# A change to a kernel

A Trainium2 kernel in raw Bass. Each change is traced through the code before it is run; then its result is given, and at the end why.

## The inputs

From the reference program:

~~~python
D_MODEL = 1024
BATCH = 1
SEQ = 256
DEPTH = 4
N_MIXERS = 3
N_CONV_LAYERS = (DEPTH + 2) // 3
N_LRU_LAYERS = (DEPTH + 1) // 3
N_MLA_LAYERS = DEPTH // 3
CONV_WIDTH = 3
LRU_WIDTH = 1280
LRU_BLOCKS = 10
LRU_BLOCK_W = LRU_WIDTH // LRU_BLOCKS
LRU_CONV_WIDTH = 4
LRU_C = 8.0
MLA_HEADS = 8
Q_LORA_RANK = 384
KV_LORA_RANK = 256
QK_NOPE_DIM = 128
QK_ROPE_DIM = 64
V_HEAD_DIM = 128
ROPE_THETA = 10000.0
Q_BLOCK = 128
D_FF = ((8 * D_MODEL // 3 + 255) // 256) * 256
NORM_EPS = 1e-6
DEPTH_2 = 2
GRID_W = 64
CTX_LEN = 256
N_MIXERS_2 = 2
N_ATT_LAYERS = (DEPTH_2 + 1) // 2
N_MLSTM_LAYERS = DEPTH_2 // 2
ATT_HEADS = 8
ATT_KV_HEADS = 2
ATT_GROUP = ATT_HEADS // ATT_KV_HEADS
ATT_HEAD_DIM = D_MODEL // ATT_HEADS
ROPE_PAIRS_PER_AXIS = ATT_HEAD_DIM // 4
MLSTM_HEADS = 4
MLSTM_V_DIM = D_MODEL // MLSTM_HEADS
MLSTM_QK_DIM = MLSTM_V_DIM // 2
MLSTM_CONV_W = 3
MLSTM_CHUNK = 64
D_FF_2 = 2816
N_MOD = 9
DEEPNORM_ALPHA = (2.0 * DEPTH_2) ** 0.25
LN_EPS = 1e-5
RMS_EPS = 1e-6
def setup_inputs(seed=0):
    out = dict(first_inputs(seed))
    for name, value in second_inputs(seed + 1).items():
        if name != "x":
            out[name + "_2"] = value
    return out
def setup_inputs(seed=0):
    import zlib
    import numpy as np
    out = dict(_drawn_inputs(seed))
    spreads = {}
    factors = {'lru_conv_b': 8.0,
     'lru_gate_a_b': 8.0,
     'lru_gate_x_b': 8.0,
     'mla_q_norm': 8.0,
     'mla_kv_norm': 8.0,
     'mla_qn_norm': 8.0,
     'mla_qr_norm': 8.0,
     'mla_kn_norm': 8.0,
     'mla_kr_norm': 8.0,
     'ctx_2': 5.026,
     'ada_b_2': 6.459,
     'att_q_gain_2': 25.854,
     'att_k_gain_2': 26.404,
     'ml_conv_w_2': 2.725,
     'ml_conv_b_2': 64.0,
     'ml_norm_g_2': 47.738}
    for name, (base, spread) in spreads.items():
        noise = np.random.default_rng([zlib.crc32(name.encode()), seed]).standard_normal(out[name].shape)
        drawn = base * np.exp(spread * noise) if base else spread * noise
        out[name] = __import__('jax').numpy.asarray(drawn.astype(out[name].dtype))
    for name, factor in factors.items():
        out[name] = (out[name] * factor).astype(out[name].dtype)
    return out
~~~

## The kernel

This version passes the check below. Parts that the changes do not touch are left out, as marked.

~~~python
from contextlib import ExitStack
import math
import numpy as np
import concourse.bass as bass
from concourse import mybir
P = 128
D = 1024
T = 256
T2 = 2 * T
KD = D // P
FF = 2816
KF = FF // P
# ... lines 13 to 15 left out
HEADS, ROPE, NOPE = 8, 64, 128
Q_RANK, KV_RANK = 384, 256
N_MOD = 9
# ... lines 19 to 23 left out
AHEAD = 3
FIRST_SPLITS = (2, 4, 6)
BANKS = 4
MOD_WIDTH = 512
MOD_GROUPS = DEPTH_2 * N_MOD * D // MOD_WIDTH
MOD_BODIES = MOD_GROUPS // DEPTH
MOD_SLOTS = 4
MOD_AFTER = {0: (0, 1), 1: (2,), 2: (3,), 3: ()}
# ... lines 32 to 58 left out
N_ML_CONST = 3 * P
class Product:
    def __init__(self, name, outs, ktiles, width, weights, row=0, cuts=None, per_chunk=1, cols=None,
                 readers=None, mods=None):
        self.name, self.outs, self.ktiles, self.width = name, outs, ktiles, width
        self.weights, self.row = weights, row
# ... lines 65 to 68 left out
        self.mods = mods
# ... lines 70 to 127 left out
class Tally:
    def __init__(self, engine, sem):
        self.engine, self.sem, self.n, self.i, self.per = engine, sem, 0, None, 0
    def at(self, n):
        return n if self.i is None else n + self.i * self.per
    def did(self, ins, by=1):
        ins.then_inc(self.sem, by)
        self.n += by
        return self.n
    def expect(self, by=1):
        self.n += by
        self.engine.wait_ge(self.sem, self.at(self.n))
        return self.n
    def need(self, n):
        if n > 0:
            self.engine.wait_ge(self.sem, self.at(n))
    def skip(self, n=1):
        self.n += n
    def link(self, ins):
        self.need(self.did(ins))
# ... lines 148 to 152 left out
def build_blocks(nc, dram, out):
    stages = plan()
    first_out, first_chunk, o, c = [], [], 0, 0
# ... lines 156 to 195 left out
    with ctx:
        def sem(name):
            return ctx.enter_context(nc.semaphore(name))
        place = [nc.sbuf_base + (-nc.sbuf_base) % 32]
        def sb(name, shape, dt=F32, at=None):
            where = place if at is None else at
            t = nc.alloc_sbuf_tensor_at(name, shape, dt, offset=where[0])
            size = 4
            for x in shape[1:]:
                size *= x
            where[0] += size + (-size) % 32
            assert where[0] <= nc.sbuf_usable_end, (name, where[0], nc.sbuf_usable_end)
            return t
# ... lines 209 to 217 left out
        mod_rows = silu[0:4, :, T:T2]
# ... lines 219 to 230 left out
        at = [region]
# ... lines 232 to 234 left out
        at = [region]
# ... lines 236 to 240 left out
        at = [region]
# ... lines 242 to 251 left out
        at = [region]
# ... lines 253 to 270 left out
        at = [region]
# ... lines 272 to 278 left out
        at = after_mla
# ... lines 280 to 284 left out
        at = [region]
        ml_const = sb("ml_const", [P, N_ML_CONST], F32, at)
        ml_pad = sb("ml_pad", [P, 2, T + 2], F32, at)
        ml_cv = sb("ml_cv", [P, 2, 2, T], F32, at)
        ml_q = sb("ml_q", [P, 4, T], F32, at)
        ml_k = sb("ml_k", [P, 4, T2], F32, at)
        ml_vt = sb("ml_vt", [P, 4, D], F32, at)
        ml_og = sb("ml_og", [P, KD, T], F32, at)
# ... lines 293 to 305 stand in the diff
        lo_split = sem("lo_split")
        part_used = sem("part_used")
        out_ready = sem("out_ready")
        read_dve = sem("read_dve")
        read_act = sem("read_act")
        operand_ready = sem("operand_ready")
        dve_step = sem("dve_step")
# ... lines 313 to 316 left out
        mod_landed = [sem(f"mod_landed_{i}") for i in range(MOD_SLOTS)]
        mod_hi_split = sem("mod_hi_split")
        mod_lo_split = sem("mod_lo_split")
        mod_used = sem("mod_used")
        mod_rows_copied = sem("mod_rows_copied")
# ... lines 322 to 329 left out
        pe_ready = sem("pe_ready")
# ... lines 331 to 334 left out
        probs_ready = sem("probs_ready")
        probs_scaled = sem("probs_scaled")
        transposed = sem("transposed")
        turned = sem("turned")
# ... lines 339 to 344 stand in the diff
        stored = sem("stored")
        def const(name, n=None, rows=P):
            a = CONST_AT[name]
            return cst[0:rows, a:a + (n or CONST_SIZES[name])]
        def param(name, i=0, rows=P):
            a = PARAM_AT[name] + i
            return par[0:rows, a:a + 1]
        ones = const("ones")
# ... lines 353 to 356 left out
        def mla_norms():
            sel = [ma_const[0:32, P * n:P * n + P] for n in range(5)]
            one = [const("ident", rows=32)[:, r:r + 1].to_broadcast([32, P]) for r in range(16)]
            return ([(ma_q[:, h, :], h, False, param("qn_norm"), one[h]) for h in range(8)]
                    + [(ma_k[:, h, :], 8 + h, False, param("kn_norm"), one[8 + h]) for h in range(8)]
                    + [(ma_q[:, 8 + n, :], 16 + 2 * n, True, param("qr_norm"), sel[n]) for n in range(4)]
                    + [(ma_k[:, 8, :], 24, True, param("kr_norm"), sel[4])])
        def gqa_norms():
            one = [const("ident", rows=32)[:, r:r + 1].to_broadcast([32, P]) for r in range(16)]
# ... lines 366 to 369 left out
        def mla_units():
            units = []
            for h in range(HEADS):
                half = slice(64 * (h % 2), 64 * (h % 2) + 64)
                for i in range(2):
                    rows, keys = slice(i * P, i * P + P), (i + 1) * P
# ... lines 376 to 379 left out
        def gqa_units():
            units = []
            for h in range(HEADS):
                for i in range(4):
                    keys = slice(0, T2) if i < 2 else slice(T, T2)
                    units.append(([(ga_q[:, h, i * P:i * P + P], ga_k[:, h // 4, keys])],
# ... lines 386 to 396 left out
                groups.append(([(ga_vt[:, 2 + kt, v], kt, 0) for kt in range(2)],
                               x_hi[:, h, T:T2], x_lo[:, h, T:T2]))
            return groups
        def lat_keys(direction):
# ... lines 401 to 409 stand in the diff
            def small(dst, src):
                sp.dma_start(dst, src).then_inc(inputs_landed, 16)
            def load(k, j, i, iterations, per):
                s = stages[k]
                c = first_chunk[k] + j
# ... lines 415 to 419 left out
                if s.per_chunk > 1:
                    row, a = s.row + j, 0
                    step = per
                else:
                    row, a = s.row + tiles[0][0], tiles[0][1] * P
                    step = 4
                n = len(tiles) * P
                src = dram[s.weights][row if i is None else row + i * step, :, a:a + n]
                sp.dma_start(raw[:, c % SLOTS, 0:n], src).then_inc(landed[c % SLOTS], 16)
# ... lines 429 to 431 left out
            for k, s in enumerate(stages):
                start, count, per = bodies(k)
# ... lines 434 to 448 left out
        def _(pool):
# ... lines 450 to 453 left out
            pool.dma_start(ma_pos[:], dram["positions"].to_broadcast([P, T])).then_inc(consts_landed, 16)
# ... lines 455 to 457 left out
            pool.dma_start(ml_const[:], dram["ml_consts"]).then_inc(consts_landed, 16)
        @block.tensor
        def _(pe):
# ... lines 461 to 511 left out
            def modulation(g, o, i):
                for j in MOD_AFTER[o]:
                    n = MOD_SLOTS * g + j + 1
                    pe.wait_ge(mod_lo_split, n if i is None else n + i * MOD_SLOTS)
# ... lines 516 to 521 left out
                    m.then_inc(mod_used, 1)
                if o == 3:
                    pe.wait_ge(mod_rows_copied, g + 1 if i is None else g + 1 + i)
# ... lines 525 to 587 left out
            def attention(units, groups):
                u0, g0 = cnt["u"], cnt["g"]
                def scores(u):
                    parts, keys, _ = units[u]
                    if u >= 2:
                        pe.wait_ge(probs_ready, u0 + u - 1)
                    for n, (q, kx) in enumerate(parts):
                        m = pe.matmul(ps[:, 4 + u % 2, 0:keys], q, kx, start=(n == 0), stop=(n == len(parts) - 1))
                    m.then_inc(scores_ready, 1)
                def turn(u):
                    keys = units[u][1]
# ... lines 599 to 605 left out
                def values(g):
                    pe.wait_ge(turned, u0 + 2 * g + 2)
                    if g >= 2:
                        pe.wait_ge(operand_ready, opnd.n + g - 1)
                    parts = groups[g][0]
                    for n, (v, kt, a) in enumerate(parts):
                        m = pe.matmul(ps[:, g % 2, a:T], v, so_pt[:, g % 2, kt, a:T], start=(n == 0),
                                      stop=(n == len(parts) - 1), skip_group_check=True)
                    m.then_inc(pv_done, 1)
                scores(0)
                for u in range(len(units)):
                    if u + 1 < len(units):
                        scores(u + 1)
                    if u % 2 == 0 and u >= 2:
                        values(u // 2 - 1)
                    turn(u)
                values(len(groups) - 1)
                cnt["u"] += len(units)
                cnt["g"] += len(groups)
            def mlstm():
                from_dve.expect()
                for t in range(4):
# ... lines 628 to 657 stand in the diff
                for h in range(4):
                    from_act.expect()
                    for v in range(2):
                        m = pe.matmul(ps[:, 4 + h, 0:T], ones, ml_sq(h, v), start=(v == 0),
                                      stop=(v == 1))
                    mine.did(m)
            pe.wait_ge(inputs_landed, 48)
            for k, s in enumerate(stages):
                if s.mods == 0:
                    from_dve.expect()
                opnd.n = operands_before[k] + FRESH[s.name]
                if s.name == "mla_uq":
# ... lines 670 to 696 left out
        def _(dve):
            step = Tally(dve, dve_step)
# ... lines 699 to 703 left out
            to_pe, from_pe = Tally(dve, dve_ready), Tally(dve, pe_ready)
            to_act, from_act = Tally(dve, for_act), Tally(dve, for_dve)
            head_sq, head_sq_used = Tally(dve, head_squares), Tally(dve, head_squares_used)
            region_done = Tally(dve, region_free)
            tallies = dict(step=step, opnd=opnd, silus=silus)
            link = step.link
            cnt = dict(u=0, g=0)
            split_to = [0]
            tt, ts, stt = dve.tensor_tensor, dve.tensor_scalar, dve.scalar_tensor_tensor
            def split(c, i=None, iterations=1, per=0):
                k, j = owner[c]
                n = len(stages[k].tiles_of(j)) * P
                slot = c % SLOTS
                dve.wait_ge(hi_split, linear(lambda x: x + 1, c, per, i, iterations))
                tt(w_lo[:, slot, 0:n], raw[:, slot, 0:n], w_hi[:, slot, 0:n].bitcast(F32),
                   ALU.subtract).then_inc(lo_split, 1)
            def split_ahead(k, o):
                last = min(first_chunk[k] + stages[k].chunk_of(o)[-1] + AHEAD, n_chunks - 1)
                while split_to[0] <= last:
# ... lines 723 to 732 stand in the diff
                       ALU.subtract).then_inc(mod_lo_split, 1)
            def arrived(k, o, i=None, iterations=1):
                g = first_out[k] + o
                dve.wait_ge(out_ready, linear(lambda x: x + 1, g, 4, i, iterations))
                s = stages[k]
# ... lines 738 to 742 left out
            def next_operand(o, gain, first=False):
                from_act.expect()
                opnd.did(stt(x_lo[:, o, 0:T], res[:, o, 0:T], gain, x_hi[:, o, 0:T].bitcast(F32),
                             ALU.mult, ALU.subtract))
                from_act.expect()
                if o == 0:
                    ins = dve.tensor_copy(acc[:, 0:T], silu[:, 0, 0:T])
                else:
                    ins = tt(acc[:, 0:T], acc[:, 0:T], silu[:, o % 2, 0:T], ALU.add)
# ... lines 752 to 774 left out
            def read_out(k, o, layer, i=None, iterations=1):
# ... lines 776 to 849 left out
                elif name == "att_in":
                    dst = ga_q[:, o, :] if o < 8 else ga_k[:, o - 8, :] if o < 10 else ga_v[:, o - 10, :]
                    done_with(dve.tensor_copy(dst, bank))
                elif name == "ml_in":
                    if o == 0:
                        link(ts(ml_row[:, 0, :], bank[0:64, :], param("ml_bias_i", rows=64), None, ALU.add))
                        done_with(dve.tensor_copy(ml_row[:, 1, :], bank[64:P, :]))
                        link(ts(ml_row[:, 1, :], ml_row[:, 1, :], param("ml_bias_f", rows=64), None, ALU.add))
                    elif o < 9:
                        taps = [param("ml_conv_w", (o - 1) * 3 + j) for j in range(3)]
                        if o >= 3:
                            from_act.expect()
                        if o < 5:
                            done_with(dve.tensor_copy(ml_pad[:, 0, 1:T + 1], bank))
                            conv(ml_cv[:, o % 2, 0, :], lambda j: ml_pad[:, 0, j:j + T], taps, T,
                                 bias=param("ml_conv_b", o - 1), last=to_act.did)
                        else:
                            done_with(dve.tensor_copy(ml_pad[:, :, 1:T + 1], bank.rearrange("p (a t) -> p a t", a=2)))
                            conv(ml_cv[:, o % 2, :, :], lambda j: ml_pad[:, :, j:j + T], taps, T2,
# ... lines 869 to 874 stand in the diff
                s = stages[k]
                bank = arrived(k, o)
                w = s.width
                hs = halves(w)
                for a, b, v in hs:
                    gate = mod[:, layer, (2 + 3 * pos) * KD + o, v:v + 1]
                    ins = ts(prod[:, a:b], bank[:, a:b], gate, None, ALU.mult)
                    if b == w:
                        bank_read(k, o, ins)
                    else:
                        step.did(ins)
                link(stt(res[:, o, 0:w], res[:, o, 0:w], ALPHA, prod[:, 0:w], ALU.mult, ALU.add))
                if o == 0:
                    link(dve.tensor_copy(acc[:, 0:w], res[:, o, 0:w]))
                else:
                    ins = tt(acc[:, 0:w], acc[:, 0:w], res[:, o, 0:w], ALU.add)
# ... lines 891 to 893 left out
            def modulated(o, layer, pos, width):
                if o >= 2:
                    opnd.need(opnd.n - 1)
                for a, b, v in halves(width):
                    shift = mod[:, layer, 3 * pos * KD + o, v:v + 1]
                    scale = mod[:, layer, (3 * pos + 1) * KD + o, v:v + 1]
# ... lines 900 to 922 left out
            def log_sigmoid(x, t, n):
                link(stt(t[0], x, -1.0, x, ALU.mult, ALU.max))
                to_act.did(ts(t[0], t[0], -1.0, None, ALU.mult))
                from_act.expect()
                to_act.did(ts(t[2], t[1], 1.0, None, ALU.add))
                from_act.expect()
                link(stt(t[1], t[2], -1.0, t[1], ALU.add, ALU.subtract))
                link(dve.reciprocal(t[2], t[2]))
                link(tt(t[1], t[1], t[2], ALU.mult))
                link(tt(t[0], t[0], t[1], ALU.subtract))
                link(stt(x, x, 0.0, t[0], ALU.min, ALU.subtract))
# ... lines 934 to 969 left out
            def attention(units, groups, scale, masked):
                u0, g0 = cnt["u"], cnt["g"]
                def maximum(u):
                    keys, mask = units[u][1], units[u][2]
                    m = so_m[:, u % 2, :]
                    dve.wait_ge(scores_ready, u0 + u + 1)
                    src = ps[:, 4 + u % 2, 0:keys]
                    if u >= 2:
                        dve.wait_ge(probs_ready, u0 + u - 1)
                    if masked:
                        link(stt(so_s[:, u % 2, 0:keys], src, scale, mask, ALU.mult, ALU.add))
                        dve.tensor_reduce(m[:, 0:1], so_s[:, u % 2, 0:keys], AX.X, ALU.max,
                                          negate=True).then_inc(max_ready, 1)
                    else:
                        link(dve.tensor_reduce(m[:, 1:2], src, AX.X, ALU.max, negate=True))
                        ts(m[:, 0:1], m[:, 1:2], scale, None, ALU.mult).then_inc(max_ready, 1)
                def normalise(u):
                    keys = units[u][1]
                    dve.wait_ge(probs_ready, u0 + u + 1)
                    link(dve.reciprocal(so_m[:, u % 2, 3:4], so_m[:, u % 2, 2:3]))
                    p = so_p[:, u % 2, 0:keys]
                    ts(p, p, so_m[:, u % 2, 3:4], None, ALU.mult).then_inc(probs_scaled, 1)
# ... lines 992 to 997 left out
                        maximum(u + 1)
                    if u % 2 == 1 and u >= 3:
                        result(u // 2 - 1)
                    normalise(u)
# ... lines 1002 to 1014 stand in the diff
                        first = initial
                        for a in (T, 0):
                            d, s_, one = dst[rows, a:a + T], src[rows, a:a + T], r[3][rows, a:a + T]
                            if rev:
                                d, s_, one = d[:, ::-1], s_[:, ::-1], one[:, ::-1]
                            link(dve.tensor_tensor_scan(d, one, s_, first, ALU.mult, op))
                            end = a if rev else a + T - 1
                            first = dst[rows, end:end + 1]
                scan(r[4], r[1], 0.0, ALU.add)
                to_pe.did(tt(r[2], r[0], r[4], ALU.subtract))
# ... lines 1025 to 1069 stand in the diff
                    for v in range(2):
                        x = ml_h[:, 2 * h + v, :]
                        ins = tt(x, x, ml_den[:, 0, :], ALU.subtract)
                        (to_act.did if v else step.did)(ins)
                    to_act.need(to_act.n)
                from_pe.skip(4)
                for h in range(4):
                    from_act.expect()
                    link(dve.reciprocal(ml_q[:, h, :], ml_q[:, h, :]))
                    for v in range(2):
                        n = 2 * h + v
                        x = ml_h[:, n, :]
                        link(tt(x, x, ml_q[:, h, :], ALU.mult))
                        link(stt(x, x, param("ml_norm_g", n), ml_og[:, n, :], ALU.mult, ALU.mult))
                        to_operand(x_hi[:, n, 0:T], x_lo[:, n, 0:T], x)
            def run(k, layer, pos):
                s = stages[k]
                count = sum(bodies(k, AHEAD)[:2]) if s.name in ("ffn_in", "ffn_in_2") else 0
                if s.mods is not None:
                    count = MOD_BODIES
                def one(o, i=None, iterations=1):
                    if s.readers[o] == "act":
                        return
                    if s.name in ("ffn_out_2", "att_out", "ml_out"):
                        delta(k, o, layer, pos)
                    else:
                        read_out(k, o, layer, i, iterations)
                o = 0
                if count:
                    split_ahead(k, 0)
                    assert split_to[0] == first_chunk[k] + AHEAD + 1
                    one(0)
                    split_ahead(k, 1)
                    one(1)
                    split_modulation(s, 1)
                    split_ahead(k, 2)
                    one(2)
                    split_modulation(s, 2)
                    split_ahead(k, 3)
                    one(3)
                    split_modulation(s, 3)
                    counts = dict(step=4, opnd=2, silus=2) if s.name == "ffn_in" else dict(step=2, opnd=2, silus=0)
                    with dve.Fori(0, count - 1) as i:
# ... lines 1113 to 1120 stand in the diff
                    split_to[0] += 4 * (count - 1)
                    o = 4 * count
                for o in range(o, s.outs):
                    split_ahead(k, o)
                    one(o)
                    split_modulation(s, o)
            def modulation(m):
                dve.wait_ge(mod_turned, (m + 1) * MOD_GROUPS // DEPTH_2)
                a = PARAM_AT["ada_b"] + 72 * m
                tt(mod[:, m], ps[:, 7, 0:144].rearrange("p (n v) -> p n v", v=2),
                   par[:, a:a + 72].unsqueeze(2).to_broadcast([P, 72, 2]), ALU.add).then_inc(mod_read, 1)
                dve.wait_ge(mod_read, m + 1)
                for q in range(3):
                    x = mod[:, m, (3 * q + 1) * KD:(3 * q + 2) * KD, :]
                    link(ts(x, x, 1.0, None, ALU.add))
                    if q != 1:
                        x = mod[:, m, (3 * q + 2) * KD:(3 * q + 3) * KD, :]
                        link(ts(x, x, 0.5, None, ALU.mult))
                for q in range(3):
# ... lines 1140 to 1142 left out
                    shift, scale = mod[:, m, 3 * q * KD:(3 * q + 1) * KD, :], mod[:, m, (3 * q + 1) * KD:(3 * q + 2) * KD, :]
# ... lines 1144 to 1236 left out
        def _(act):
# ... lines 1238 to 1241 left out
            to_pe, from_pe = Tally(act, act_ready), Tally(act, pe_ready)
            from_dve, to_dve = Tally(act, for_act), Tally(act, for_dve)
# ... lines 1244 to 1248 left out
            def split(c, i=None, iterations=1, per=0):
                k, j = owner[c]
                n = len(stages[k].tiles_of(j)) * P
                slot = c % SLOTS
                v = 16 * (c // SLOTS + 1)
                act.wait_ge(landed[slot], v if i is None else v + i * (16 * (per // SLOTS)))
                before = c - SLOTS
                if before >= 0:
                    v = linear(lambda x: done[x][1], before, per, i, iterations)
                    act.wait_ge(out_ready if done[before][0] == "out" else part_used, v)
                f(w_hi[:, slot, 0:n], raw[:, slot, 0:n], ACT.Copy).then_inc(hi_split, 1)
            def split_ahead(k, o):
                last = min(first_chunk[k] + stages[k].chunk_of(o)[-1] + AHEAD, n_chunks - 1)
                while split_to[0] <= last:
                    split(split_to[0])
                    split_to[0] += 1
            def mod_load(g, j, i=None):
                if g > 0:
                    n = MOD_SLOTS * (g - 1) + j + 1
                    act.wait_ge(mod_lo_split, n if i is None else n + i * MOD_SLOTS)
                src = MOD_SLOTS * g + j
                src = dram["w_ada"][src if i is None else src + i * MOD_SLOTS]
                act.dma_start(mod_w[:, 4 * j:4 * j + 4, T:T2],
                              src.rearrange("p (a b) -> p a b", b=T)).then_inc(mod_landed[j], 16)
            def mod_split(g, j, i=None):
                act.wait_ge(mod_landed[j], 16 * (g + 1) if i is None else 16 * (g + 1) + i * 16)
                if g > 0:
                    n = MOD_SLOTS * (g - 1) + j + 1
                    act.wait_ge(mod_used, n if i is None else n + i * MOD_SLOTS)
                rows = slice(4 * j, 4 * j + 4)
                f(mod_w_hi[:, rows, :], mod_w[:, rows, T:T2], ACT.Copy).then_inc(mod_hi_split, 1)
            def modulation(s, o, i=None):
# ... lines 1281 to 1303 stand in the diff
            def next_operand(o, gain):
                to_dve.did(f(x_hi[:, o, 0:T], res[:, o, 0:T], ACT.Identity, scale=gain))
                to_dve.did(f(silu[:, o % 2, 0:T], res[:, o, 0:T], ACT.Square))
            def modulated(o, layer, pos, w):
                for a, b, v in ((0, T, 0), (T, T2, 1))[:w // T]:
                    ins = f(x_hi[:, o, a:b], res[:, o, a:b], ACT.Identity,
                            bias=mod[:, layer, 3 * pos * KD + o, v:v + 1],
                            scale=mod[:, layer, (3 * pos + 1) * KD + o, v:v + 1])
                to_dve.did(ins)
            def read_out(k, o, i=None, iterations=1, layer=0):
# ... lines 1314 to 1316 left out
                if name == "ffn_in" and o % 2 == 0:
# ... lines 1318 to 1328 left out
                elif name == "lru_gate":
                    act.wait_ge(read_dve, freed[g][1])
                    to_dve.did(f(lr_g[:, o, :], lr_g[:, o, :], ACT.Gelu_apprx_tanh))
                elif name == "ml_in" and 1 <= o < 9:
                    from_dve.expect()
                    if o < 5:
# ... lines 1335 to 1340 stand in the diff
                    if name == "lru_gates":
                        n = o // 2
                        if o % 2 == 0:
                            ins = f(lr_r[:, n, :], bank, ACT.Sigmoid, bias=param("gate_a_b", n))
                        else:
                            ins = f(lr_i[:, n, :], bank, ACT.Sigmoid, bias=param("gate_x_b", n))
                    elif name == "ffn_in_2":
                        n = o // 2
                        if n >= 2 or i is not None:
# ... lines 1350 to 1354 left out
            def layer_norm(k, w, layer, pos):
                stat.skip()
                base = sq_used.n
                for o in range(KD):
                    from_dve.expect()
# ... lines 1360 to 1366 left out
                def affine(o):
# ... lines 1368 to 1370 left out
                    return f(res[:, o, 0:w], res[:, o, 0:w], ACT.Identity, bias=param("ln_b", n),
                             scale=param("ln_g", n))
# ... lines 1373 to 1382 left out
            def log_sigmoid(t):
                from_dve.expect()
                to_dve.did(f(t[1], t[0], ACT.Exp))
                from_dve.expect()
                to_dve.did(f(t[0], t[2], ACT.Ln))
# ... lines 1388 to 1391 left out
            def head_norms(n, width):
                stat.expect()
                std.did(f(hn_rs[:, 0:width], ps[0:32, 4, 0:width], ACT.Sqrt, bias=const("eps", rows=32),
                          scale=const("row_scale", rows=32)))
                from_pe.skip(n)
            def attention(units, groups, scale, masked):
                u0, g0 = cnt["u"], cnt["g"]
                def weights(u):
                    keys = units[u][1]
                    m = so_m[:, u % 2, :]
                    act.wait_ge(max_ready, u0 + u + 1)
                    if u >= 2:
                        act.wait_ge(transposed, u0 + u - 1)
                    src = so_s[:, u % 2, 0:keys] if masked else ps[:, 4 + u % 2, 0:keys]
                    f(so_p[:, u % 2, 0:keys], src, ACT.Exp, bias=m[:, 0:1], scale=1.0 if masked else scale,
                      accum_out=m[:, 2:3]).then_inc(probs_ready, 1)
                def turn(u):
                    keys, g = units[u][1], u // 2
# ... lines 1410 to 1413 left out
                    f(so_pt[:, g % 2, 0:keys // P, a:a + P],
                      ps[:, 6 + u % 2, 0:keys].rearrange("p (k q) -> p k q", q=P), ACT.Copy).then_inc(turned, 1)
                weights(0)
                for u in range(len(units)):
                    if u + 1 < len(units):
                        weights(u + 1)
                    turn(u)
# ... lines 1421 to 1445 stand in the diff
                    for v in range(2):
                        ins = f(ml_sq(h, v), ml_h[:, 2 * h + v, :], ACT.Square)
                    to_pe.did(ins)
                for h in range(4):
                    from_pe.expect()
                    to_dve.did(f(ml_q[:, h, :], ps[:, 4 + h, 0:T], ACT.Sqrt, bias=const("eps_ln"), scale=0.5 / P))
            def run(k, layer):
                s = stages[k]
                count = sum(bodies(k, AHEAD)[:2]) if s.name in ("ffn_in", "ffn_in_2") else 0
                if s.mods is not None:
                    count = MOD_BODIES - 1
                o = 0
                if count:
# ... lines 1459 to 1462 left out
                    with act.Fori(0, count - 1) as i:
                        silus.enter(i, 2 if s.name == "ffn_in" else 0)
                        for o in range(4, 8):
                            split(first_chunk[k] + o + AHEAD, i, count - 1, 4)
                            read_out(k, o, i, count - 1)
                            modulation(s, o, i)
                        silus.leave(count - 1)
                    split_to[0] += 4 * (count - 1)
                    o = 4 * count
# ... lines 1472 to 1575 left out
    inv = (10000.0 ** (-np.arange(0, ROPE, 2, dtype=np.float32) / ROPE)).astype(np.float32)
    put("inv_freq", inv[p % 32][:, None])
    scale = np.where(p < 16, 1.0 / NOPE, 1.0 / ROPE).astype(np.float32)
# ... lines 1579 to 1591 left out
    inv = (10000.0 ** (-np.arange(32, dtype=np.float32) / 32)).astype(np.float32)
# ... lines 1593 to 1628 left out
    for kind, at in ((0, 0), (2, 32), (1, 64), (3, 96)):
# ... lines 1630 to 1661 left out
    both = np.stack([a["c_2"].reshape(KD, P), a["c_ctx_2"].reshape(KD, P)], 0)
# ... lines 1663 to 1666 left out
def kernel(**inputs):
# ... lines 1668 to 1671 left out
    dram = {n: nc.dram_tensor(f"in_{n}", v.shape, mybir.dt.from_np(v.dtype), kind="ExternalInput").ap()
# ... lines 1673 to 1678 left out
~~~

## The check

Each version is built for the chip and then run in the instruction-level simulator with its race detector on. The run must end, and the outputs must be finite and agree with the reference within bounds. A version can fail by a data race, a semaphore race, a deadlock, NaN or inf, wrong values, a read of memory that it has not written, or a refusal by the build. The simulator fills memory that was never written with NaN and refuses most reads of bytes that still belong to an earlier tile. The race detector takes semaphore waits and drains, with what follows from them, as order. Queue order serves between TensorE's matmuls and transposes, except in the row-tile case below; on another engine it does not order a compute instruction's write after an earlier compute instruction's read, whatever the distance. It also counts as data races, when nothing orders them, two engines on one PSUM bank and 32-partition quadrant, reads included; two matmuls from different row tiles of one tiling mode into one bank and quadrant; and two Pool instructions in which different Q7 cores both read or both write the same 16 partitions, the cores being counted from each operand's start partition. A wait on an engine's compute instruction covers its earlier compute instructions. Most reads of SBUF or PSUM bytes last written under another tensor's name are refused, padding included.

## Change 1, to the kernel above

~~~diff
--- before.py
+++ after.py
@@ -293,13 +293,13 @@
         ml_row = sb("ml_row", [64, 5, T2], F32, at)
         ml_col = sb("ml_col", [P, 4, 64], F32, at)
         ml_den = sb("ml_den", [P, 2, T], F32, at)
-        ml_msk = sb("ml_msk", [P, 3 * P], F32, at)
+        ml_msk = sb("ml_msk", [P, 2, 3 * P], F32, at)
         shared = at[0]
         ml_v = sb("ml_v", [P, KD, T2], F32, at)
         at = [shared]
         ml_h = sb("ml_h", [P, KD, T], F32, at)
-        ml_e = sb("ml_e", [P, 4, T], F32, at)
-        ml_pt = sb("ml_pt", [P, 4, T], F32, at)
+        ml_e = sb("ml_e", [P, 2, 4, T], F32, at)
+        ml_pt = sb("ml_pt", [P, 2, 4, T], F32, at)
         ps = ctx.enter_context(nc.psum_tensor("ps", [P, 8, 512], F32))
         landed = [sem(f"weights_landed_{i}") for i in range(SLOTS)]
         hi_split = sem("hi_split")
@@ -339,6 +339,13 @@
         pv_done = sem("pv_done")
         head_squares = sem("head_squares")
         head_squares_used = sem("head_squares_used")
+        ml_scores_ready = sem("ml_scores_ready")
+        ml_rows_ready = sem("ml_rows_ready")
+        ml_masked_ready = sem("ml_masked_ready")
+        ml_decays_ready = sem("ml_decays_ready")
+        ml_weights_ready = sem("ml_weights_ready")
+        ml_values_ready = sem("ml_values_ready")
+        ml_values_read = sem("ml_values_read")
         for_act = sem("for_act")
         for_dve = sem("for_dve")
         result_ready = sem("result_ready")
@@ -401,9 +408,11 @@
             if direction == 0:
                 return [(2, 0, T, None), (3, 0, T, None), (0, 0, T, 0), (1, P, P, 0)]
             return [(2, 0, T, None), (3, 0, T, None), (1, 0, T, P), (0, 0, P, 2 * P)]
+        ml_steps = [(h, d) for h in range(4) for d in range(2)]
+        ML_ROWS, ML_NUM, ML_DEN = (4, 7), (5, 2), (6, 3)
         def ml_sq(h, v):
             n = 2 * h + v
-            return ml_e[:, n, :] if n < 4 else ml_pt[:, n - 4, :]
+            return ml_e[:, n // 4, n % 4, :]
         block = ctx.enter_context(nc.Block())
         @block.sync
         def _(sp):
@@ -628,30 +637,43 @@
                     m = pe.transpose(ps[:, 4, 64 * t:64 * t + 64], ml_row[:, 2, t * P:t * P + P],
                                      const("ident", rows=64)[:, 0:64])
                 mine.did(m)
-                for h in range(4):
+                def scores(h):
                     if h:
-                        from_dve.expect()
+                        pe.wait_ge(ml_weights_ready, 2 * h)
                     for t in range(4):
                         m = pe.matmul(ps[:, t // 2, (t % 2) * T:(t % 2) * T + T], ml_k[:, h, t * P:t * P + P],
                                       ml_q[:, h, :], start=True, stop=True)
-                    mine.did(m)
-                    for d in range(2):
-                        from_dve.expect()
-                        row = const("ident", rows=64)[:, 32 * d + h:32 * d + h + 1].to_broadcast([64, P])
-                        pe.matmul(ps[:, 4, 0:T], row, ml_row[:, 3, 0:T], start=True, stop=True)
-                        mine.did(pe.matmul(ps[:, 4, T:T2], row, ml_row[:, 4, 0:T], start=True, stop=True))
-                        from_dve.expect()
-                        for vt in range(2):
-                            for n, (t, a, w, _) in enumerate(lat_keys(d)):
-                                pe.matmul(ps[:, 5, vt * T + a:vt * T + a + w],
-                                          ml_vt[:, t, (2 * h + vt) * P:(2 * h + vt) * P + P],
-                                          ml_pt[:, n, 0:w], start=(n == 0), stop=(n == 3), skip_group_check=True)
+                    m.then_inc(ml_scores_ready, 1)
+                def to_all(j, source, banks, at):
+                    h, d = ml_steps[j]
+                    row = const("ident", rows=64)[:, 32 * d + h:32 * d + h + 1].to_broadcast([64, P])
+                    return pe.matmul(ps[:, banks[j % 2], at:at + T], row, ml_row[:, source, 0:T],
+                                     start=True, stop=True)
+                from_dve.expect()
+                scores(0)
+                from_dve.expect()
+                for j in range(2):
+                    to_all(j, 1, ML_ROWS, 0).then_inc(ml_rows_ready, 1)
+                for j, (h, d) in enumerate(ml_steps):
+                    if j >= 2:
+                        pe.wait_ge(ml_values_read, j - 1)
+                    to_all(j, 4, ML_DEN, T)
+                    pe.wait_ge(ml_weights_ready, j + 1)
+                    for vt in range(2):
                         for n, (t, a, w, _) in enumerate(lat_keys(d)):
-                            m = pe.matmul(ps[:, 6, a:a + w], ones, ml_pt[:, n, 0:w], start=(n == 0), stop=(n == 3),
-                                          skip_group_check=True)
-                        mine.did(m)
+                            pe.matmul(ps[:, ML_NUM[j % 2], vt * T + a:vt * T + a + w],
+                                      ml_vt[:, t, (2 * h + vt) * P:(2 * h + vt) * P + P],
+                                      ml_pt[:, j % 2, n, 0:w], start=(n == 0), stop=(n == 3), skip_group_check=True)
+                    for n, (t, a, w, _) in enumerate(lat_keys(d)):
+                        m = pe.matmul(ps[:, ML_DEN[j % 2], a:a + w], ones, ml_pt[:, j % 2, n, 0:w], start=(n == 0),
+                                      stop=(n == 3), skip_group_check=True)
+                    m.then_inc(ml_values_ready, 1)
+                    if d == 1 and h < 3:
+                        scores(h + 1)
+                    if j + 2 < len(ml_steps):
+                        to_all(j + 2, 1, ML_ROWS, 0).then_inc(ml_rows_ready, 1)
                 for h in range(4):
-                    from_dve.expect()
+                    pe.wait_ge(ml_values_read, 2 * h + 2)
                     for v in range(2):
                         m = pe.matmul(ps[:, h, 0:T], ones, ml_h[:, 2 * h + v, :], start=(v == 0), stop=(v == 1))
                     mine.did(m)
@@ -723,10 +745,11 @@
                     split(split_to[0])
                     split_to[0] += 1
             def split_modulation(s, o, i=None):
-                if s.mods is None or o // 4 >= MOD_BODIES or o % 4 == 0:
+                body, o = (o - 2) // 4, (o - 2) % 4
+                if s.mods is None or not 0 <= body < MOD_BODIES:
                     return
-                for j in MOD_AFTER[o % 4 - 1]:
-                    n = MOD_SLOTS * (s.mods + o // 4) + j + 1
+                for j in MOD_AFTER[o]:
+                    n = MOD_SLOTS * (s.mods + body) + j + 1
                     dve.wait_ge(mod_hi_split, n if i is None else n + i * MOD_SLOTS)
                     rows = slice(4 * j, 4 * j + 4)
                     tt(mod_w_lo[:, rows, :], mod_w[:, rows, T:T2], mod_w_hi[:, rows, :].bitcast(F32),
@@ -869,6 +892,12 @@
                                  bias=param("ml_conv_b", o - 1), last=to_act.did)
                     else:
                         done_with(dve.tensor_copy(ml_v[:, o - 9, :], bank))
+                        if o <= 10:
+                            from_act.expect()
+                        if o == 10:
+                            ml_log_forget()
+                        elif o == 13:
+                            ml_decay_rows()
             def halves(width):
                 return [(0, T, 0)] + ([(T, T2, 1)] if width == T2 else [])
             def delta(k, o, layer, pos):
@@ -1002,13 +1031,12 @@
                 result(len(groups) - 1)
                 cnt["u"] += len(units)
                 cnt["g"] += len(groups)
-            def mlstm():
-                for _ in range(2):
-                    from_act.expect()
-                link(ts(ml_q[:], ml_q[:], P ** -0.5, None, ALU.mult))
+            def ml_log_forget():
                 r = [ml_row[:, n, :] for n in range(5)]
                 log_sigmoid(r[1], [r[2], r[3], r[4]], T2)
                 link(dve.memset(r[3], 1.0))
+            def ml_decay_rows():
+                r = [ml_row[:, n, :] for n in range(5)]
                 def scan(dst, src, initial, op):
                     for lo, rev in ((0, False), (32, True)):
                         rows = slice(lo, lo + 32)
@@ -1025,45 +1053,61 @@
                 to_pe.need(to_pe.n)
                 scan(r[1], r[2], 0.0, ALU.max)
                 to_act.did(tt(r[4][:, 0:T], r[4][:, 0:T], r[1][:, 0:T], ALU.add))
+            def mlstm():
                 from_act.expect()
+                to_pe.did(ts(ml_q[:], ml_q[:], P ** -0.5, None, ALU.mult))
                 from_pe.skip(len_transposes(4 * KD))
                 from_pe.expect()
-                link(dve.tensor_copy(ml_col[:], ps[:, 4, 0:T].rearrange("p (t r) -> p t r", t=4)))
-                to_pe.did(dve.tensor_copy(r[3][:, 0:T], r[1][:, 0:T]))
-                for h in range(4):
-                    from_pe.expect()
-                    for d in range(2):
-                        from_pe.expect()
-                        keys = lat_keys(d)
-                        n = 0
-                        for t, a, w, m in keys[2:]:
-                            ins = tt(ml_msk[:, n:n + w], ps[:, 4, a:a + w], ml_const[:, m:m + w], ALU.add)
-                            (to_act.did if n else step.did)(ins)
-                            n += w
-                        from_act.expect()
-                        for n, (t, a, w, _) in enumerate(keys):
-                            at_ = (t % 2) * T + a
-                            ins = tt(ml_pt[:, n, 0:w], ps[:, t // 2, at_:at_ + w], ml_e[:, n, 0:w], ALU.mult)
-                            (to_pe.did if n == 3 else step.did)(ins)
-                        from_pe.expect()
-                        den, inv = ml_den[:, 0, :], ml_den[:, 1, :]
-                        link(dve.tensor_copy(den, ps[:, 6, 0:T]))
-                        link(stt(inv, den, -1.0, den, ALU.mult, ALU.max))
-                        link(tt(inv, inv, ps[:, 4, T:T2], ALU.max))
-                        link(dve.reciprocal(inv, inv))
-                        by = 1 if d == 0 else 2 if h < 3 else 4
-                        for v in range(2):
-                            dst, src = ml_h[:, 2 * h + v, :], ps[:, 5, v * T:v * T + T]
-                            if d == 0:
-                                ins = tt(dst, src, inv, ALU.mult)
-                            else:
-                                link(tt(den, src, inv, ALU.mult))
-                                ins = tt(dst, dst, den, ALU.add)
-                            if v == 1:
-                                to_pe.did(ins, by)
-                                to_pe.need(to_pe.n)
-                            else:
-                                link(ins)
+                to_pe.did(dve.tensor_copy(ml_col[:], ps[:, 4, 0:T].rearrange("p (t r) -> p t r", t=4)))
+                to_pe.need(to_pe.n)
+                def masked(j):
+                    dve.wait_ge(ml_rows_ready, j + 1)
+                    if j >= 2:
+                        dve.wait_ge(ml_decays_ready, j - 1)
+                    n = 0
+                    for t, a, w, m in lat_keys(ml_steps[j][1])[2:]:
+                        ins = tt(ml_msk[:, j % 2, n:n + w], ps[:, ML_ROWS[j % 2], a:a + w], ml_const[:, m:m + w],
+                                 ALU.add)
+                        n += w
+                    ins.then_inc(ml_masked_ready, 1)
+                def weights(j):
+                    h, d = ml_steps[j]
+                    dve.wait_ge(ml_scores_ready, h + 1)
+                    dve.wait_ge(ml_decays_ready, j + 1)
+                    if j >= 2:
+                        dve.wait_ge(ml_values_ready, j - 1)
+                    for n, (t, a, w, _) in enumerate(lat_keys(d)):
+                        at_ = (t % 2) * T + a
+                        ins = tt(ml_pt[:, j % 2, n, 0:w], ps[:, t // 2, at_:at_ + w], ml_e[:, j % 2, n, 0:w], ALU.mult)
+                    ins.then_inc(ml_weights_ready, 1)
+                def values(j):
+                    h, d = ml_steps[j]
+                    dve.wait_ge(ml_values_ready, j + 1)
+                    den, inv = ml_den[:, 0, :], ml_den[:, 1, :]
+                    link(dve.tensor_copy(den, ps[:, ML_DEN[j % 2], 0:T]))
+                    link(stt(inv, den, -1.0, den, ALU.mult, ALU.max))
+                    link(tt(inv, inv, ps[:, ML_DEN[j % 2], T:T2], ALU.max))
+                    link(dve.reciprocal(inv, inv))
+                    num = ps[:, ML_NUM[j % 2], :]
+                    if d == 0:
+                        step.did(tt(ml_h[:, 2 * h, :], num[:, 0:T], inv, ALU.mult))
+                        tt(ml_h[:, 2 * h + 1, :], num[:, T:T2], inv, ALU.mult).then_inc(ml_values_read, 1)
+                    else:
+                        step.did(tt(den, num[:, 0:T], inv, ALU.mult))
+                        step.did(tt(inv, num[:, T:T2], inv, ALU.mult))
+                        dve.wait_ge(ml_values_read, j)
+                        step.need(step.n)
+                        step.did(tt(ml_h[:, 2 * h, :], ml_h[:, 2 * h, :], den, ALU.add))
+                        tt(ml_h[:, 2 * h + 1, :], ml_h[:, 2 * h + 1, :], inv, ALU.add).then_inc(ml_values_read, 1)
+                    dve.wait_ge(ml_values_read, j + 1)
+                masked(0)
+                for j in range(len(ml_steps)):
+                    if j + 1 < len(ml_steps):
+                        masked(j + 1)
+                    weights(j)
+                    if j >= 1:
+                        values(j - 1)
+                values(len(ml_steps) - 1)
                 for h in range(4):
                     from_pe.expect()
                     link(ts(ml_den[:, 0, :], ps[:, h, 0:T], 1.0 / (2 * P), None, ALU.mult))
@@ -1113,8 +1157,12 @@
                         for name, t in tallies.items():
                             t.enter(i, counts[name])
                         for o in range(4, 8):
-                            split(first_chunk[k] + o + AHEAD, i, count - 1, 4)
-                            one(o, i, count - 1)
+                            if s.name == "ffn_in":
+                                one(o, i, count - 1)
+                                split(first_chunk[k] + o + AHEAD, i, count - 1, 4)
+                            else:
+                                split(first_chunk[k] + o + AHEAD, i, count - 1, 4)
+                                one(o, i, count - 1)
                             split_modulation(s, o, i)
                         for t in tallies.values():
                             t.leave(count - 1)
@@ -1281,23 +1329,20 @@
                 if s.mods is None:
                     return
                 body, o = o // 4, o % 4
-                if 1 <= body <= MOD_BODIES:
+                if o == 3 and 1 <= body <= MOD_BODIES:
                     g = s.mods + body - 1
-                    if o == 0 and g + 1 < MOD_GROUPS:
-                        mod_load(g + 1, MOD_SLOTS - 1, i)
-                    elif o == 3:
-                        n = MOD_SLOTS * (g + 1)
-                        act.wait_ge(mod_used, n if i is None else n + i * MOD_SLOTS)
-                        f(mod_rows, ps[0:4, 6, :].rearrange("p (a b) -> p a b", b=T),
-                          ACT.Copy).then_inc(mod_rows_copied, 1)
-                if body < MOD_BODIES:
-                    g = s.mods + body
-                    if o >= 2 and g + 1 < MOD_GROUPS:
-                        for j in MOD_AFTER[o - 2]:
+                    n = MOD_SLOTS * (g + 1)
+                    act.wait_ge(mod_used, n if i is None else n + i * MOD_SLOTS)
+                    f(mod_rows, ps[0:4, 6, :].rearrange("p (a b) -> p a b", b=T),
+                      ACT.Copy).then_inc(mod_rows_copied, 1)
+                if 0 <= (4 * body + o - 3) // 4 < MOD_BODIES:
+                    g = s.mods + (4 * body + o - 3) // 4
+                    if g + 1 < MOD_GROUPS:
+                        for j in MOD_AFTER[(o - 3) % 4]:
                             mod_load(g + 1, j, i)
-                    if o >= 1:
-                        for j in MOD_AFTER[o - 1]:
-                            mod_split(g, j, i)
+                if body < MOD_BODIES and o >= 1:
+                    for j in MOD_AFTER[o - 1]:
+                        mod_split(s.mods + body, j, i)
             def deviation(dst, src, n, eps):
                 stat.expect()
                 std.did(f(dst, src, ACT.Sqrt, bias=eps, scale=1.0 / n))
@@ -1335,6 +1380,13 @@
                         to_dve.did(f(ml_q[:, o - 1, :], ml_cv[:, o % 2, 0, :], ACT.Silu))
                     else:
                         to_dve.did(f(ml_k[:, o - 5, :], ml_cv[:, o % 2, :, :].rearrange("p a t -> p (a t)"), ACT.Silu))
+                elif name == "ml_in" and o in (10, 13):
+                    r = [ml_row[:, n, :] for n in range(5)]
+                    if o == 10:
+                        log_sigmoid([r[2], r[3], r[4]])
+                    else:
+                        from_dve.expect()
+                        to_dve.did(f(r[4][:, 0:T], r[4][:, 0:T], ACT.Exp, scale=-1.0))
                 elif s.readers[o] == "act":
                     act.wait_ge(out_ready, linear(lambda x: x + 1, g, 4, i, iterations))
                     bank = ps[:, g % BANKS, 0:(s.cols[o] if s.cols else s.width)]
@@ -1421,25 +1473,19 @@
                 cnt["u"] += len(units)
                 cnt["g"] += len(groups)
             def mlstm():
-                r = [ml_row[:, n, :] for n in range(5)]
-                log_sigmoid([r[2], r[3], r[4]])
-                from_dve.expect()
-                to_dve.did(f(r[4][:, 0:T], r[4][:, 0:T], ACT.Exp, scale=-1.0))
                 from_pe.skip(1)
-                for h in range(4):
-                    from_pe.skip(1)
-                    for d in range(2):
-                        from_pe.skip(2)
-                        from_dve.expect()
-                        n_at = 0
-                        for n, (t, a, w, m) in enumerate(lat_keys(d)):
-                            if m is None:
-                                src = ps[:, 4, 0:T]
-                            else:
-                                src, n_at = ml_msk[:, n_at:n_at + w], n_at + w
-                            col = 32 * d + h
-                            ins = f(ml_e[:, n, 0:w], src, ACT.Exp, bias=ml_col[:, t, col:col + 1], scale=-1.0)
-                        to_dve.did(ins)
+                for j, (h, d) in enumerate(ml_steps):
+                    act.wait_ge(ml_masked_ready, j + 1)
+                    if j >= 2:
+                        act.wait_ge(ml_weights_ready, j - 1)
+                    n_at, col = 0, 32 * d + h
+                    for n, (t, a, w, m) in enumerate(lat_keys(d)):
+                        if m is None:
+                            src = ps[:, ML_ROWS[j % 2], 0:T]
+                        else:
+                            src, n_at = ml_msk[:, j % 2, n_at:n_at + w], n_at + w
+                        ins = f(ml_e[:, j % 2, n, 0:w], src, ACT.Exp, bias=ml_col[:, t, col:col + 1], scale=-1.0)
+                    ins.then_inc(ml_decays_ready, 1)
                 from_pe.skip(4)
                 for h in range(4):
                     from_dve.expect()
~~~

### Trace

1. Hunks in order.
- SBUF: `ml_msk` [P,2,384]; `ml_e`, `ml_pt` [P,2,4,T]; both overlays start at `shared`.
- Seven new `ml_*` semaphores.
- `ml_steps` (8 pairs), bank pairs rows (4,7), num (5,2), den (6,3); `ml_sq` now inside `ml_e`.
- PE `mlstm`: scores in banks 0 and 1, pipelined steps, row sources 1 and 4.
- DVE `split_modulation`: offset now `o - 2`.
- DVE `ml_in`: `from_act.expect()` at o=9,10, `ml_log_forget` at 10, `ml_decay_rows` at 13.
- DVE `mlstm`: `masked`, `weights`, `values`, with `ml_den`.
- DVE loop: `one` before `split` for `ffn_in`.
- ACT `modulation`: loads at `o - 3`.
- ACT `ml_in` at o=10 and 13; ACT `mlstm` on the new semaphores.

2. Space. `ml_v` is 8·512·4 = 16384 B. `ml_h`+`ml_e`+`ml_pt` were 8192+4096+4096 = 16384 B and are now 8192·3 = 24576 B; `ml_msk` adds 1536 B. The growth is 9728 B. The value of `region` is left out, so no total can be formed. `ml_sq` index n//4 is 0 or 1 and n%4 is 0..3, all inside `ml_e`.

3. Modulation split. MOD_GROUPS = 2·9·1024/512 = 36, MOD_BODIES = 9. DVE o=1 gives body -1 and returns. o=2 gives j=0,1 of group 0; o=3 gives j=2; o=4 gives j=3. In the loop, o=6 gives body 1 with `i * MOD_SLOTS`. The last trip (i=7) ends at o=35; the tail's o=36 gives body 8, j=3. No group is lost.

4. Modulation loads. ACT o=3 loads j=0,1 of group 1 and waits for lo_split 1 and 2, given at DVE o=2. ACT o=4 loads j=2 (DVE o=3), o=5 loads j=3 (DVE o=4). ACT splits j=0 of group 1 at o=5 and j=3 at o=7, after those loads. Each wait names an earlier DVE step. The placement of PE's calls is left out; `mod_rows_copied` at o == 3 pairs with ACT's copy for `body - 1`, which suggests one body of lag.

5. DVE `ffn_in` order. `one(o)` needs chunk o's split, while the delayed split is o+3; `assert split_to[0] == first_chunk[k] + AHEAD + 1` and the preceding trips have covered up to o+2. Output o can therefore arrive.

6. Do the `for_dve` counts pair up? Silu increments for o=1..8 are eight. DVE takes six at o=3..8 and two at o=9,10. Then `log_sigmoid` takes two, answered by ACT at o=10; ACT's exp at o=13 answers `mlstm`'s first expect. The reverse direction has eight conv signals, two from `log_sigmoid` and one from `r[4]`. The counts match. DVE's split for o=10 precedes `one(10)`, so this meeting does not block output 10.

7. The `to_pe` order: r[2] at o=13, scaled `ml_q`, then `ml_col`. PE takes three expects, for the transposes, `scores(0)` and the rows. Whether the `ml_v` transposes use this tally in between is in left-out lines. Row 4 is safe: DVE waits for ACT's exp before the `ml_q` signal. Row 1 was finished by DVE before that signal too.

8. Rows and masks. PE puts rows 0 in bank 4 and rows 1 in bank 7. `masked(j)` reads, then increments `ml_masked_ready`; ACT waits for j+1 before reading the same bank, so DVE and ACT do not meet there. PE rewrites that bank for j+2 only after `ml_weights_ready` j+1, and `weights(j)` waited for `ml_decays_ready` j+1. For j=2, `masked` waits for decays 1 before overwriting `ml_msk` slot 0. This closes.

9. Scores and weights. `scores(1)` waits for weights 2, after DVE read banks 0 and 1 for j=0,1. `weights(2)` waits for `ml_values_ready` 1 before overwriting `ml_pt` slot 0. ACT at j=2 waits for weights 1 before overwriting `ml_e` slot 0.

10. Num and den banks. Step 2 of PE waits for `ml_values_read` 1 before banks 6 and 5. Step 1 uses banks 3 and 2. In the den bank, `to_all` fills columns 256..511 first; the later start=True on columns 0..255 clears bits, not data, as the Trainium skill's PSUM page states, and nothing accumulates onto the upper half. The two vt groups run one after the other. This is sound.

11. Cycle check: DVE runs masked 0, masked 1, weights 0, masked 2, weights 1, values 0. `masked(2)` needs rows 3, issued by PE after step 0, which needs only weights 1. `weights(1)` needs decays 2. PE's step 2 wait for values_read 1 follows `values(0)`. At the end, weights(7), values(6), values(7) feed the final wait 8. No cycle shows.

12. Inside `values(j)` with d=0 (j=0): `link` on den, inv, max and reciprocal orders each result. Two products read `inv` and write separate halves of `ml_h`; the closing `dve.wait_ge(ml_values_read, j + 1)` covers both before the next call overwrites `den` or `inv`.

13. With d=1 (j=1) there are two adjacent lines:
`step.did(tt(den, num[:, 0:T], inv, ALU.mult))`
`step.did(tt(inv, num[:, T:T2], inv, ALU.mult))`.
The first reads all of `ml_den[:, 1, :]` on 128 partitions; the second writes those same 1024 bytes per partition. Is there a wait between them? `did` is `ins.then_inc(self.sem, by)` and a count; it does not wait. The waits `dve.wait_ge(ml_values_read, j)` and `step.need(step.n)` both come after the second instruction.

14. Could something earlier order them? The preceding `link(dve.reciprocal(inv, inv))` completes before the first product, so it says nothing about the first product's read. The check states that outside TensorE queue order does not order a write after an earlier read. The second instruction's own read of `inv` is elementwise in place and harmless; the first one's read is the open access. The removed code used `link(tt(den, src, inv, ALU.mult))` and never overwrote `inv` with a product, so its wait went with the rewrite. The pair recurs at j=1,3,5,7.

15. The remainder of that branch: `step.need(step.n)` orders both products before the two adds, and `ml_values_read` j orders the d=0 halves of `ml_h`. The final norm waits for 8 and reads `ml_h` afterwards.

16. Weighing: the unseen space total and transposes' waits stay open, but no printed line shows them failing. The write of `inv` behind an unwaited read of `inv` on VectorE is present on every schedule. Values would probably still be right, since both instructions stream in order, so the race detector is what should object. The forecast is a data race in `values(1)`.

Verdict before the run: it fails with a data race (chance of passing: 7 in 100).

### Result

The version failed with a data race.

~~~text
PsumBankConflict: PSUM bank conflict (core 0): DVE READ(ps) and the earlier PE WRITE(ps) both use PSUM bank 2, partitions 0-31, and nothing orders them: the earlier instruction is PE instruction #16309 and engine DVE is only synchronized with PE instructions through #16303.
Prior Instruction I-12902 :  PE Matmult out=[dt.float32@ps_set+1024:[[4096, 128], [1, 256]]] in=[dt.float32@ml_h_123_set+1280:[[2048, 128], [1, 256]], dt.float32@cst_62_set+128:[[517, 128], [1, 128]]] start_tensor_calc=False stop_tensor_calc=True tile_size=(128, 128) tile_position=(0, 0)  update:S[pe_ready]++1
Current Instruction I-19344 : DVE TensorTensor wait:S[dve_step]>=976 out=[dt.float32@ml_den_120_set:[[512, 128], [1, 256]]] in=[dt.float32@ps_set+1024:[[4096, 128], [1, 256]], dt.float32@ml_den_120_set+256:[[512, 128], [1, 256]]] op=AluOpType.mult  update:S[dve_step]++1
~~~

## Trying a fix

PE's write is the closing mean matmul for h=2, v=1: `ps` offset 1024 is bank 2 and `ml_h` offset 1280 is row 5. DVE's read is `tt(den, num[:, 0:T], inv, ALU.mult)` in `values(7)`: `ML_NUM[1]` is bank 2. The changed line `pe.wait_ge(ml_values_read, 2 * h + 2)` waits only for 6, the end of `values(5)`, so the mean may overwrite step 7's unread numerator. Heads 0 and 1 use the score banks, released by weights 8; head 3 already waits for 8. Head 2 can wait for it too; moving its bank instead would need DVE's read of `ps[:, h, 0:T]` changed with it. Step 15 took 8 for every head. Separately, steps 13 and 14 show an unwaited overwrite of `inv`, unnamed in this message; `link` supplies that wait.

~~~diff
--- before.py
+++ after.py
@@ -674,5 +674,5 @@
                         to_all(j + 2, 1, ML_ROWS, 0).then_inc(ml_rows_ready, 1)
                 for h in range(4):
-                    pe.wait_ge(ml_values_read, 2 * h + 2)
+                    pe.wait_ge(ml_values_read, 2 * h + 2 if h < 2 else len(ml_steps))
                     for v in range(2):
                         m = pe.matmul(ps[:, h, 0:T], ones, ml_h[:, 2 * h + v, :], start=(v == 0), stop=(v == 1))
@@ -1094,5 +1094,5 @@
                         tt(ml_h[:, 2 * h + 1, :], num[:, T:T2], inv, ALU.mult).then_inc(ml_values_read, 1)
                     else:
-                        step.did(tt(den, num[:, 0:T], inv, ALU.mult))
+                        link(tt(den, num[:, 0:T], inv, ALU.mult))
                         step.did(tt(inv, num[:, T:T2], inv, ALU.mult))
                         dve.wait_ge(ml_values_read, j)
~~~

With 8 awaited, `values(7)` has read banks 2 and 3 before head 2's mean starts. PE has already issued step 7 and signalled `ml_values_ready` 8, so the later wait closes no cycle. `link` keeps the same `dve_step` count and finishes the first read of `inv` before its overwrite. No space or semaphore total moves. The remaining risk is a fault after this point, in the norm or in left-out lines; the printed counts there pair up. Chance of passing: 88 in 100.

The patched version passed the check.

The pass confirms the longer wait, which cures the fault: PE now writes head 2's sum only after DVE's last numerators are read. It gives up the overlap of that sum with `values(6)` and `values(7)`. The `link` adds order that no run shows to be needed; the failing run raised nothing at the same pair in `values(1)`, `values(3)` and `values(5)`. The patched version was not run on a chip.

## Why change 1 failed

The rule is in the check and in the Trainium skill's PSUM page: two engines on one bank and quadrant need order between them. Before the change the numerator sat in bank 5, which none of the four mean sums used, and the last `by` of 4 released the sums only after the final step. A chip would be harmed too: a collision is an error with wrong data, and PE may overwrite unread numerators (not run).

The trace in hindsight. Right kind, wrong cause. Steps 13, 14 and 16 blamed the write of `inv`; the failing run reached `values(7)`, past the same pair in `values(1)`, `values(3)` and `values(5)`, without a report there. Step 16's "a data race in `values(1)`" is therefore false. By the check's stated rule the pair looked open; why it is accepted stays unexplained. The patched version waits between the two lines, so its pass does not judge them. Step 15's "The final norm waits for 8" is false: the sums waited for 2, 4, 6 and 8. Step 10's "This is sound" covers the step loop but left out these sums. Step 2's space doubt is settled by the build, step 7's tally doubt by the patched version's pass. Steps 2, 4 and 7 leaned on left-out lines.

To carry over. When a pipelined loop gains a second PSUM bank set, list the banks that the code just after the loop reads or writes. Check that each such access is ordered after the loop's last access by another engine to the same bank and quadrant, by its own wait or by an earlier one; here heads 0 and 1 were covered by the earlier wait for weights 8, and head 2 by none.
